# A change to a kernel

A Trainium2 kernel in Tile. Each change is traced through the code before it is run; then its result is given, and at the end why.

## The inputs

From the reference program:

~~~python
D_MODEL = 1024
BATCH = 1
SEQ = 1024
DEPTH = 2
EPS = 1e-6
ROPE_THETA = 10000.0
MASK_VALUE = -1e30
DN_HEADS = 4
DN_DK = 128
DN_DV = 128
DN_CONV = 4
DN_CHUNK = 64
SC_CHANNELS = 512
SC_CONV = 3
HG_HEADS = 4
HG_DK = 128
HG_DV = 128
HG_CHUNK = 64
SWA_PATTERNS = ((128, 1), (512, 4), (2048, 16))
SWA_HEADS = 4
SWA_DH = 128
FFN_HIDDEN = -(-8 * D_MODEL // (3 * 256)) * 256
DN_W = DN_HEADS * DN_DK
DN_VW = DN_HEADS * DN_DV
AB_SPLITS = (2 * DN_W + DN_VW, DN_VW, DN_HEADS, DN_HEADS, SC_CHANNELS, SC_CHANNELS, SC_CHANNELS)
AB_IN = sum(AB_SPLITS)
AB_OUT = DN_VW + SC_CHANNELS
HG_W = HG_HEADS * HG_DK
HG_VW = HG_HEADS * HG_DV
SWA_W = len(SWA_PATTERNS) * SWA_HEADS * SWA_DH
CD_SPLITS = (HG_W, HG_W, HG_VW, HG_VW, SWA_W, SWA_W, SWA_W)
CD_IN = sum(CD_SPLITS)
CD_OUT = HG_VW + SWA_HEADS * SWA_DH
N_EVEN = (DEPTH + 1) // 2
N_ODD = DEPTH // 2
kernel_name = 'hybrid_deltanet_shortconv_hgrn2_dilated_swa'
_drawn_inputs = setup_inputs
def setup_inputs(seed: int = 0) -> dict:
    key = jax.random.key(seed)
    keys = iter(jax.random.split(key, 24))
    f32 = jnp.float32
    def dense(shape, fan_in):
        return jax.random.normal(next(keys), shape, f32) * (fan_in ** -0.5)
    def gain(shape):
        return 1.0 + 0.02 * jax.random.normal(next(keys), shape, f32)
    x = jax.random.normal(next(keys), (BATCH, SEQ, D_MODEL), f32)
    norm_mix_g = gain((DEPTH, D_MODEL))
    norm_ffn_g = gain((DEPTH, D_MODEL))
    norm_final_g = gain((D_MODEL,))
    ab_w_in = dense((N_EVEN, D_MODEL, AB_IN), D_MODEL)
    dn_conv_w = dense((N_EVEN, DN_CONV, 2 * DN_W + DN_VW), DN_CONV)
    dn_a_log = jnp.log(jax.random.uniform(next(keys), (N_EVEN, DN_HEADS), f32, 1.0, 16.0))
    dt = jnp.exp(jax.random.uniform(next(keys), (N_EVEN, DN_HEADS), f32, math.log(1e-3), math.log(1e-1)))
    dn_dt_bias = dt + jnp.log(-jnp.expm1(-dt))
    dn_norm_g = gain((N_EVEN, DN_DV))
    sc_conv_w = dense((N_EVEN, SC_CONV, SC_CHANNELS), SC_CONV)
    ab_w_out = dense((N_EVEN, AB_OUT, D_MODEL), AB_OUT)
    cd_w_in = dense((N_ODD, D_MODEL, CD_IN), D_MODEL)
    hg_lower_bounds = 0.1 * jax.random.normal(next(keys), (N_ODD, HG_W), f32)
    hg_norm_g = gain((N_ODD, HG_DV))
    cd_w_out = dense((N_ODD, CD_OUT, D_MODEL), CD_OUT)
    ffn_w_gate = dense((DEPTH, D_MODEL, FFN_HIDDEN), D_MODEL)
    ffn_w_up = dense((DEPTH, D_MODEL, FFN_HIDDEN), D_MODEL)
    ffn_w_down = dense((DEPTH, FFN_HIDDEN, D_MODEL), FFN_HIDDEN)
    return {'x': x, 'norm_mix_g': norm_mix_g, 'norm_ffn_g': norm_ffn_g, 'norm_final_g': norm_final_g,
            'ab_w_in': ab_w_in, 'dn_conv_w': dn_conv_w, 'dn_a_log': dn_a_log, 'dn_dt_bias': dn_dt_bias,
            'dn_norm_g': dn_norm_g, 'sc_conv_w': sc_conv_w, 'ab_w_out': ab_w_out,
            'cd_w_in': cd_w_in, 'hg_lower_bounds': hg_lower_bounds, 'hg_norm_g': hg_norm_g,
            'cd_w_out': cd_w_out, 'ffn_w_gate': ffn_w_gate, 'ffn_w_up': ffn_w_up, 'ffn_w_down': ffn_w_down}
def setup_inputs(seed=0):
    import zlib
    import numpy as np
    out = dict(_drawn_inputs(seed))
    spreads = {}
    factors = {'norm_ffn_g': 3.262, 'norm_final_g': 2.998, 'dn_norm_g': 7.178, 'hg_norm_g': 8.0}
    for name, (base, spread) in spreads.items():
        noise = np.random.default_rng([zlib.crc32(name.encode()), seed]).standard_normal(out[name].shape)
        drawn = base * np.exp(spread * noise) if base else spread * noise
        out[name] = jnp.asarray(drawn.astype(out[name].dtype))
    for name, factor in factors.items():
        out[name] = (out[name] * factor).astype(out[name].dtype)
    return out
~~~

## The kernel

This version passes the check below. Parts that the changes do not touch are left out, as marked.

~~~python
from contextlib import ExitStack
import numpy as np
import concourse.bass as bass
import concourse.tile as tile
from concourse import mybir
from concourse._compat import with_exitstack
F32 = mybir.dt.float32
F32R = mybir.dt.float32r
I32 = mybir.dt.int32
AF = mybir.ActivationFunctionType
ALU = mybir.AluOpType
PSUM = bass.MemoryType.PSUM
DRAM = bass.MemoryType.DRAM
MULT, ADD, SUB, MAX, MIN = ALU.mult, ALU.add, ALU.subtract, ALU.max, ALU.min
P = 128
T_LEN = 1024
DM = 1024
KT = DM // P
NH = 2
HT = 512
ALL = slice(0, HT)
EPS = 1e-6
NEG = -1e30
NF = 22
# ... lines 25 to 30 stand in the diff
LV_SMALL = (1, 2, 4, 8, 16)
CX = 3 * P + P + 96
# ... lines 33 to 35 left out
    for layer in range(2):
        n += [("g", layer, f) for f in range(NF)] + [("u", layer, f) for f in range(NF)]
    return {k: i for i, k in enumerate(n)}
W_AT = weight_chunks()
@with_exitstack
def hybrid_trunk_kernel(ctx: ExitStack, tc: tile.TileContext, x_t, w_all, w_down, w_ba, vecs, c_f, c_i, c_rope, out):
    nc = tc.nc
    V, S, G, T = nc.vector, nc.scalar, nc.gpsimd, nc.tensor
    dma = nc.sync.dma_start
    def pool(name, side="left", space=None):
# ... lines 46 to 52 left out
    ring = ctx.enter_context(pool("ring", side="right"))
    const = ctx.enter_context(pool("const", side="right"))
    ps = ctx.enter_context(pool("ps", space=PSUM))
    dr = ctx.enter_context(pool("dr", space=DRAM))
# ... lines 57 to 69 left out
    def psg():
        return ps.tile([P, HT], F32, tag="g", name="psg", bufs=2)
    def psu():
        return ps.tile([P, HT], F32, tag="u", name="psu", bufs=3)
    def psm():
        return ps.tile([P, HT], F32, tag="m", name="psm", bufs=3)
    def split(hi, lo, src, eng=V):
        S.copy(hi, src)
        eng.tensor_tensor(lo, src, hi.bitcast(F32), op=SUB)
    def unit():
        return ring.tile([P, 2, DM], F32R, tag="w", name="w", bufs=4)
    def wload(*names, ahead=0):
        us = []
        for n in names:
            us.append(unit())
            raw = ring.tile([P, DM], F32, tag="raw", name="raw", bufs=2)
# ... lines 86 to 89 left out
    def wk(w, i):
        return tuple(w[i][:, z, :].rearrange("p (k c) -> p k c", k=KT) for z in range(2))
    def mm3(o, terms, first=True, last=True, **kw):
# ... lines 93 to 99 left out
    def proj(w, hn, order=range(KT), o=None, first=True, last=True):
        o = psu() if o is None else o
        mm3(o, [(w[0][:, k, :], w[1][:, k, :], hk(hn, 0, k), hk(hn, 1, k)) for k in order], first, last)
        return o
    def quarter(pool_=None, name="hn"):
        p, n = (hnp, 8) if pool_ is None else (pool_, 6)
        return tuple(p.tile([P, KH, HT], F32R, tag="hn", name=name + "hl"[z], bufs=n) for z in range(2))
# ... lines 107 to 109 left out
        def __init__(self, es):
            self.hp = es.enter_context(pool("trunk", side="right"))
            self.short = es.enter_context(ExitStack())
            self.p = self.short.enter_context(pool("tmp", side="right"))
            self.h = {}
            self.acc, self.sq = {}, {}
        def tmp(self, tag, shape=(HT,), bufs=1, dt=F32):
            return self.p.tile([P] + list(shape), dt, tag=tag, name=tag, bufs=bufs)
        def begin(self, half, src, ds=range(KT)):
# ... lines 119 to 126 left out
        def piece(self, half, d, eng=None, cols=ALL, n=None, alone=True):
# ... lines 128 to 141 left out
        def sums(self, half, cols=ALL):
# ... lines 143 to 155 left out
        def inverse(self, st, rows, n):
            T.transpose(st[:, P:P + n * 32], rows, ident[0:n * 32, 0:n * 32])
            v = self.tmp("v4", (4,), 2)[:, 0:n]
            V.tensor_copy(v, st[:, P:P + n * 32:32])
            return self.power(v)
# ... lines 161 to 164 left out
        def rms(self, half, cols=ALL):
            return self.inverse(*self.sums(half, cols))
# ... lines 167 to 185 left out
        def scale(self, half, row, pb, ks=range(KT)):
            for k in ks:
                h = self.at(half, k)
                V.scalar_tensor_tensor(h, h, vec[:, row + k:row + k + 1], pb, op0=MULT, op1=MULT)
        def norm(self, half, row, dg=None):
# ... lines 191 to 196 left out
    def splits(q, src, ks=((0, 2), (2, 4)), eng=V):
# ... lines 198 to 200 left out
        pb = tr.spread(dg)
        b11, b21 = quarter(), quarter()
# ... lines 203 to 207 left out
    class Up:
        def __init__(self, layer, left):
            self.layer, self.left, self.n = layer, left, 0
            self.hid = dr.tile([NH, NF, P, HT], F32, name=f"hid{layer}")
            self.ts = dr.tile([4, NF // 2, P, HT], F32, name=f"ts{layer}")
            self.sums_d = dr.tile([4, P, ND], F32, name=f"sd{layer}")
            self.tiles, self.mid, self.blocks, self.block = {}, {}, 0, None
            self.units = {f: {} for f in range(NF)}
# ... lines 216 to 225 stand in the diff
            i = self.n - 9
            return self.right.tile([P, 2, DM], F32R, tag=f"w{i % 6}", name="w", bufs=1) if i >= 0 and i % 6 < 2 else unit()
        def part(self, f, src, left, right, later=None, u=None):
            u = u or self.take()
# ... lines 230 to 236 left out
        def named(self, f, u, left, right):
            v = u.rearrange("p z (k c) -> p z k c", k=KT)
            for i, n in enumerate((left, right)):
                if n:
                    self.units[f][n] = tuple(v[:, z, i * KH:(i + 1) * KH] for z in range(2))
        def sums(self, a, b):
            s = self.left.tile([P, DM], F32, tag="s", name="ws", bufs=1)
            G.tensor_tensor(s[:, HT:], b[:, :HT], b[:, HT:], op=ADD)
            G.tensor_tensor(s[:, :HT], s[:, HT:], a[:, :HT], op=SUB)
            return s
        def sums_late(self, a, b, s):
            G.tensor_tensor(b[:, :HT], a[:, :HT], b[:, :HT], op=SUB)
            G.tensor_tensor(a[:, HT:], a[:, HT:], s[:, :HT], op=SUB)
        def part_a(self, f, a):
            self.part(f, a, "a11", "a12")
        def part_b(self, f, s):
            self.part(f, s, "s2", "s1")
        def part_c(self, f, b):
            self.part(f, b, "s3", "a22")
        def part_d(self, f, a):
            self.part(f, a, None, "s4")
        def prod(self, o, f, name, b, first=True, last=True, ks=range(KH)):
            w = self.units[f][name]
            mm3(o, [(w[0][:, k, :], w[1][:, k, :], b[0][:, k, :], b[1][:, k, :]) for k in ks], first, last,
                skip_group_check=True)
        def p1(self, f, b):
            self.x[f] = psu()
            self.prod(self.x[f], f, "a11", b)
        def p2(self, f, b, y):
            self.y[f] = y
            self.prod(y, f, "a12", b)
        def snap(self, f):
            g = self.g1[f] = self.gate()
            S.copy(g, self.x[f])
            return g
        def add11(self, f, g):
            V.tensor_tensor(g, g, self.y.pop(f), op=ADD)
# ... lines 274 to 277 left out
        def scratch(self, name):
            return self.snaps.tile([P, HT], F32, tag="kl", name=name, bufs=6)
        def p5(self, f, t1, z):
            self.z[f] = z
            self.prod(z, f, "s1", t1)
        def kept(self, left, name):
            if left:
                return self.scratch(name)
            return self.right.tile([P, HT], F32, tag="kr", name=name, bufs=2)
        def p6(self, f, t2):
            self.prod(self.x[f], f, "s2", t2, first=False)
            s = self.u2[f] = self.kept(f < 3, "u2")
            S.copy(s, self.x[f])
        def p7(self, f, t3):
            self.prod(self.x[f], f, "s3", t3, first=False)
        def add22(self, f):
            c = self.c22[f] = self.kept(f >= 3, "c22")
            S.copy(c, self.x[f])
            V.tensor_tensor(c, c, self.z[f], op=ADD)
# ... lines 297 to 354 left out
        def prepared(self, f, src, left, right, u=None):
            todo = []
            self.part(f, src, left, right, todo.append, u)
            return todo[0]
# ... lines 359 to 414 left out
        def last_pair(self, b11, b21, b22, t1, t2, t3, t4, hx):
# ... lines 416 to 418 left out
                return self.left.tile([P, DM], F32, tag="spare", name="raw", bufs=1)
            def other():
                return self.left.tile([P, DM], F32, tag="s", name="raw", bufs=1)
            def turn():
                return ring.tile([P, DM], F32, tag="raw", name="raw", bufs=2)
# ... lines 424 to 429 left out
                q = (p or hnp).tile([P, KH, HT], F32R, tag="hn", name="hidq", bufs=6 if p else 8)
# ... lines 431 to 483 left out
            self.end(f, t4, b22)
        def turn(self, tr, row, b11, b21, hx, close, left, right):
            def sub(eng, dst, x, y):
                eng.tensor_tensor(dst, x, y, op=SUB)
# ... lines 488 to 499 stand in the diff
            self.named(1, xu, "s2", "s1")
            self.part_a(0, g0)
            self.part_a(1, ga)
            self.part_a(2, w2)
# ... lines 504 to 506 left out
            low = self.prepared(0, s, "s2", "s1")
# ... lines 508 to 532 left out
            def high(t, src, cs=(lo, hi)):
                for c in cs:
                    S.copy(t[0][:, c, :], src[:, c, :])
            def rest(t, src):
                for c in (lo, hi):
                    sub(V, t[1][:, c, :], src[:, c, :], t[0][:, c, :].bitcast(F32))
# ... lines 539 to 596 left out
            low = self.prepared(3, a, "a11", "a12")
            self.end(0, t4, b22)
            low()
            s = self.sums(a, b)
            self.w3 = a, b, s
# ... lines 602 to 607 stand in the diff
        places = iter("hhxxxx" "hhhhxx" "hhxxxx" "hhhhxx" "hhxxxx" "xxhhhh")
        x = [up.bank, psm(), psm(), psm()]
        z = [psg(), psg(), psu(), psu()]
        def weights(src, n):
            w = unit()
            raw = ring.tile([P, DM], F32, tag="raw", name="raw", bufs=2)
# ... lines 614 to 619 left out
            q = p.tile([P, KH, HT], F32R, tag="hn", name="hidq", bufs=b)
# ... lines 621 to 624 left out
        def add(half, d, o, cols=ALL, done=True):
# ... lines 626 to 652 left out
        b1, b2 = slice(0, NK), slice(NK, NF)
# ... lines 654 to 662 left out
        for n, (w_src, _, banks, new, then) in enumerate(products):
# ... lines 664 to 710 left out
    def mixer_ab(hn, rb, hp, tr, first, later, second, close, wba):
# ... lines 712 to 722 left out
        tri, turn = masks[:, 0, :], masks[:, 1, :]
# ... lines 724 to 726 left out
        def lead(o, half, carry=None):
# ... lines 728 to 734 left out
        sums = psm()
# ... lines 736 to 752 left out
        def terms(i, ks, wz, hz, first=False, last=False):
# ... lines 754 to 758 left out
        terms(0, (0,), 0, 0, first=True)
# ... lines 760 to 762 left out
        terms(1, ka, 0, 0, first=True)
# ... lines 764 to 771 left out
        parts = tr.sums(0)
        os3.append(proj(wk(wvz, 0), hn[0], (0,), last=False))
        r = tr.inverse(*parts)
        u, raw = later
        S.copy(u[:, 0, :], raw)
        wvz.append(u)
        proj(wk(wvz, 0), hn[0], (1, 2, 3), os3[2], first=False, last=False)
        pb = tr.spread(r)
        proj(wk(wvz, 0), hn[0], range(KH, KT), os3[2], first=False)
# ... lines 781 to 795 left out
        proj(wk(wqk, 1), hn[1], range(1, KT), early[1, 1], first=False)
# ... lines 797 to 799 left out
        with ExitStack() as es:
# ... lines 801 to 880 left out
                        cs = fil.tile([P, 2 + T_LEN], F32, tag="cs", name="cs", bufs=1)
# ... lines 882 to 908 left out
            if True:
# ... lines 910 to 984 left out
                def step(u, i):
# ... lines 986 to 988 left out
                    elif k == "A" and waiting:
                        chunk_mats(*waiting.pop(0))
                for u in range(8):
# ... lines 992 to 1006 left out
                    waiting.append((h, half, kk, v))
# ... lines 1008 to 1229 left out
            work, left = small(), [0]
            def tick():
                left[0] -= 1
                if left[0] < 1:
                    left[0] = next(work, 1000)
            with tc.manual_schedule(engines={mybir.EngineType.PE}):
                left[0] = next(work)
# ... lines 1237 to 1243 stand in the diff
        scr_g = dr.tile([NH, 4, P, HT], F32, name="scr_g")
        SCALE = P ** -0.5
        with ExitStack() as es:
            def tl(tag, shape=(HT,), bufs=1):
                return wp.tile([P] + list(shape), F32, tag=tag, name=tag, bufs=bufs)
            def hl(tag, shape=(HT,), bufs=1):
                return hp.tile([P] + list(shape), F32, tag=tag, name=tag, bufs=bufs)
            def c4(ap):
                return ap.rearrange("p (c t) -> p c t", c=4)
            def v_rows(w, tick, dst, tts=range(8)):
                v = [u.rearrange("p z (k e) -> p z k e", k=KH) for u in w]
                for tt in tts:
                    half, j = divmod(tt, 4)
                    o = psu()
                    t = slice(j * P, (j + 1) * P)
                    mm3(o[:, 0:256], [(hk(hn[half], 0, k)[:, t], hk(hn[half], 1, k)[:, t], v[k // KH][:, 0, k % KH],
# ... lines 1260 to 1265 stand in the diff
            raw = vec[:, R_LB:R_LB + 4]
            V.tensor_tensor(e, raw, raw, op=SUB)
            S.activation(e, e, AF.Exp)
            V.reciprocal(s2, e)
# ... lines 1270 to 1275 left out
            G.memset(attn, 0.0)
            st, carry = hl("st", (3, P)), hl("carry", (P,))
            vts, raws = {}, {}
            def hgrn_v(pair, w, tick, tts=range(8)):
# ... lines 1280 to 1285 stand in the diff
            def hgrn_w(h):
# ... lines 1287 to 1304 stand in the diff
                t = hl("t", bufs=1)
                S.activation(t, b, AF.Exp, scale=-1.0)
# ... lines 1307 to 1335 left out
                def take(lev, od):
                    V.copy_predicated(ac, ci[:, lev, None, :].to_broadcast([P, 4, 32]), c4(od))
# ... lines 1338 to 1427 left out
                o = psg()
                for c in range(4):
                    T.transpose(o[:, c * P:(c + 1) * P], os_[:, c, :], ident)
                go = hl("e4", (4, P), 3)
# ... lines 1432 to 1454 stand in the diff
                def part(o, tt, ks):
                    t = slice(tt % 4 * P, tt % 4 * P + P)
                    mm3(o, [(hk(hn[tt // 4], 0, k)[:, t], hk(hn[tt // 4], 1, k)[:, t], v[k // 2][:, 0, k % 2],
                             v[k // 2][:, 1, k % 2]) for k in ks], ks[0] == 0, ks[-1] == KT - 1)
# ... lines 1459 to 1462 left out
                for tts in ((0, 1, 2), (3,), (4,), (5, 6, 7)):
                    os_ = [psu() for _ in tts]
                    for ks in ((range(0, 2), range(2, 4), range(4, 6), range(6, 8)) if len(tts) > 1 else (range(KT),)):
                        for tt, o in zip(tts, os_):
                            part(o, tt, ks)
# ... lines 1468 to 1491 stand in the diff
                sv = scr_v[p][:, h * P:(h + 1) * P]
                if p == 0:
                    dma(vp, sv.rearrange("(j i) d -> i j d", i=P))
                elif p == 1:
                    s4 = sv.rearrange("(b i r) d -> i b r d", b=2, r=4)
# ... lines 1497 to 1506 left out
            class Attend:
                def __init__(self, h, p, q, k, vp):
                    self.h, self.p, self.q, self.k, self.vp = h, p, q, k, vp
                    self.tiles = [1 + ((p == 0 and j > 0) or (p == 1 and j % 2 == 1)) for j in range(8)]
                    self.sc, self.pt, self.po = {}, {}, None
                    self.st = tl("stat", (8, 2), 3)
                def blocks(self, n):
                    a = 0
                    for j in (2 * n, 2 * n + 1):
                        m = self.tiles[j]
                        yield j, j % 4, m, slice(a, a + m * P)
                        a += m * P
                def scores(self, n):
                    if self.p == 2:
# ... lines 1521 to 1528 stand in the diff
                        nm = self.st[:, j, 0:1]
                        V.tensor_tensor_reduce(s[:, z], o[:, z], mk, -SCALE, 3e38, ADD, MIN, nm)
# ... lines 1531 to 1541 stand in the diff
                        z = slice(j * 64, (j + 1) * 64)
                        nm = self.st[:, j, 0:1]
                        V.tensor_tensor_reduce(s[:, z], o[:, z], swam2, -SCALE, 3e38, ADD, MIN, nm)
                        S.activation(s[:, z], s[:, z], AF.Exp, scale=-1.0, bias=nm, accum_out=self.st[:, j, 1:2])
# ... lines 1546 to 1606 left out
            def combine(h, g, ol, sums):
# ... lines 1608 to 1634 left out
                yield
                o = psu()
                for j in range(4):
                    T.transpose(o[:, j * P:(j + 1) * P], t[0][:, j, 0:P], ident)
# ... lines 1639 to 1645 stand in the diff
                    h, half = divmod(u, 2)
                    while have_c[0] <= h or have_v[0] <= h // 2:
# ... lines 1648 to 1664 stand in the diff
                        line[1][0].flip(line[1][1])
                    if line[0]:
                        line[0][0].outputs(line[0][1])
                    late[:] = [c for c in late if next(c, late) is None]
                    line = [line[1], nxt]
                    busy[0] = any(line) or bool(late)
# ... lines 1671 to 1717 stand in the diff
    mes = ExitStack()
    hp = mes.enter_context(pool("mix"))
    dma(vec, vecs)
    tr.begin(0, x_t[0], (0,))
    hn = [[quarter(), quarter()] for _ in range(NH)]
# ... lines 1723 to 1725 left out
        hi, lo = hk(hn[half], 0, d), hk(hn[half], 1, d)
        S.activation(hi, x, AF.Copy, scale=g)
        V.scalar_tensor_tensor(lo, x, g, hi.bitcast(F32), op0=MULT, op1=SUB)
    def second(step, r=[]):
# ... lines 1730 to 1741 left out
        u, raw = unit(), ring.tile([P, DM], F32, tag="raw", name="raw", bufs=2)
# ... lines 1743 to 1750 left out
    E = mybir.EngineType
    ordered = ExitStack()
    ordered.enter_context(tc.manual_schedule(engines={E.PE, E.DVE, E.Activation}))
    V.memset(rb[1], 0.0)
    warm = psg()
    for _ in range(4):
# ... lines 1757 to 1766 left out
    u, raw = w0
# ... lines 1768 to 1771 left out
    first = [[u], []]
    first[0].append(arrived(*w1))
    w0, w1 = coming(("ab", 8)), coming(("ab", 12))
    ring.tile([P, 24], F32, name="pad")
# ... lines 1776 to 1787 left out
        pb = tr.spread(dg)
# ... lines 1789 to 1792 left out
    def gain(half, d, cols=ALL):
        h = tr.at(half, d)[:, cols]
        S.activation(h, h, AF.Copy, scale=vec[:, R_FIN + d:R_FIN + d + 1])
    def scaled(half, cols, pb):
        for a, b in ((0, 4), (4, 6), (6, 8)) if cols.stop < HT else ((0, 2), (2, 4), (4, 6), (6, 8)):
            h = tr.h[half][a // KH][:, a % KH:a % KH + b - a, cols]
            V.tensor_tensor(h, h, pb[:, None, :].to_broadcast([P, b - a, pb.shape[1]]), op=MULT)
            dma(out[half, a:b, :, cols].rearrange("k p t -> p k t"), h)
    for layer in range(2):
# ... lines 1802 to 1811 stand in the diff
        for half in range(NH):
            steps = out_proj(("abo", "cdo")[layer], cat[layer][half], tr, residual[half],
                             (4, 5, 6, 7, 0, 1, 2, 3), half, hp)
            for d, _ in enumerate(steps):
                if half == 1 and d == 1:
                    dg = tr.rms(0)
                if half == 1 and d == 2:
                    b1 = norm_first(tr, row, dg)
# ... lines 1820 to 1826 left out
        es = ExitStack()
        nxt = []
# ... lines 1829 to 1850 left out
        hn, residual = nxt, hd[1]
# ... lines 1852 to 1871 left out
    rope = np.zeros((P, 2, T_LEN), np.float32)
# ... lines 1873 to 1878 left out
    ab, cd = i["ab_w_in"][0], i["cd_w_in"][0]
    cd = cols(cd, 52)
# ... lines 1881 to 1884 left out
    for layer in range(2):
        blocks += [cols(i["ffn_w_gate"][layer], NF), cols(i["ffn_w_up"][layer], NF)]
    w_all = np.concatenate(blocks, axis=0)
# ... lines 1888 to 1898 left out
def kernel(**inputs):
# ... lines 1900 to 1904 left out
    for i, a in enumerate(laid_out({k: np.asarray(v) for k, v in inputs.items()})):
        arrays[f"in_{i}_dram"] = a
        args.append(nc.dram_tensor(f"in_{i}_dram", a.shape, mybir.dt.from_np(a.dtype), kind="ExternalInput").ap())
    args.append(nc.dram_tensor("out_0_dram", (NH, KT, P, HT), F32, kind="ExternalOutput").ap())
# ... lines 1909 to 1913 left out
~~~

## The check

Each version is built for the chip and then run in the instruction-level simulator with its race detector on. The run must end, and the outputs must be finite and agree with the reference within bounds. A version can fail by a data race, a semaphore race, a deadlock, NaN or inf, wrong values, a read of memory that it has not written, or a refusal by the build. The simulator fills memory that was never written with NaN and refuses most reads of bytes that still belong to an earlier tile. Tile gives a tile its slot at its first write; tiles of one tag take their slots in the order in which the code first writes them, while other ready work may be reordered; a deadlock over slots is found when the kernel is built. The race detector takes semaphore waits and drains, with what follows from them, as order. Queue order serves between TensorE's matmuls and transposes, except in the row-tile case below; on another engine it does not order a compute instruction's write after an earlier compute instruction's read, whatever the distance. It also counts as data races, when nothing orders them, two engines on one PSUM bank and 32-partition quadrant, reads included; two matmuls from different row tiles of one tiling mode into one bank and quadrant; and two Pool instructions in which different Q7 cores both read or both write the same 16 partitions, the cores being counted from each operand's start partition. A wait on an engine's compute instruction covers its earlier compute instructions. Most reads of SBUF or PSUM bytes last written under another tensor's name are refused, padding included.

## Change 1, to the kernel above

~~~diff
--- before.py
+++ after.py
@@ -25,6 +25,7 @@
 KH = KT // 2
 ND = 4 * (NF // 2) * P
 SB = 256
+PATTERNS = (1, 2, 0)
 VGROUPS = ((8, 2), (10, 2), (40, 4), (44, 4), (48, 4))
 R_MIX, R_FFN, R_FIN, R_CONV, R_SC, R_DNG, R_HGG, R_LB, R_ADT, R_END = 0, 16, 32, 40, 88, 100, 101, 102, 106, 114
 C_ID, C_DIA, C_SEL, C_SWA, C_SW2, C_TRI, C_DM, C_RM, C_END = 0, 128, 160, 168, 424, 552, 680, 808, 1320
@@ -216,10 +217,12 @@
             self.x, self.y, self.z, self.u2, self.g1, self.c22 = {}, {}, {}, {}, {}, {}
             self.snaps = self.right = None
             self.late, self.lead, self.lead_w = [], [], []
+        def source(self, kind, f):
+            return w_all[W_AT[kind, self.layer, f]]
         def raw(self, kind, f, spare=False):
             t = self.left.tile([P, DM], F32, tag="spare", name="raw", bufs=1) if spare else \
                 ring.tile([P, DM], F32, tag="raw", name="raw", bufs=2)
-            dma(t, w_all[W_AT[kind, self.layer, f]])
+            dma(t, self.source(kind, f))
             return t
         def take(self):
             self.n += 1
@@ -488,12 +491,12 @@
             xa = hx.tile([P, 2, DM], F32, tag="hn", name="xa", bufs=6)
             xu = hx.tile([P, 2, DM], F32R, tag="hn", name="xu", bufs=6)
             for i, kind in enumerate("gu"):
-                dma(xa[:, i, :], w_all[W_AT[kind, self.layer, 1]])
+                dma(xa[:, i, :], self.source(kind, 1))
             ga, sa = xa[:, 0, :], xa[:, 1, :]
             w2 = self.raw("g", 2, True)
             u0, g0 = (ring.tile([P, DM], F32, tag="raw", name="raw", bufs=2) for _ in range(2))
-            dma(g0, w_all[W_AT["g", self.layer, 0]])
-            dma(u0, w_all[W_AT["u", self.layer, 0]])
+            dma(g0, self.source("g", 0))
+            dma(u0, self.source("u", 0))
             V.tensor_tensor(sa[:, HT:], sa[:, :HT], sa[:, HT:], op=ADD)
             sub(V, sa[:, :HT], sa[:, HT:], ga[:, :HT])
             split(xu[:, 0, :], xu[:, 1, :], sa)
@@ -602,6 +605,271 @@
             self.gate11(2)
             self.end(1, t4, b22)
             self.block_load()
+            return b22, t3, t4
+    class Local(Up):
+        def __init__(self, left):
+            self.left, self.n = left, 0
+            self.qk = [dr.tile([2, P, T_LEN], F32, name=f"qk{f}") for f in range(12)]
+            self.b12 = dr.tile([P, KH, HT], F32, name="b12")
+            self.units = {f: {} for f in range(13)}
+            self.x, self.y, self.z, self.u2, self.g1, self.c22 = {}, {}, {}, {}, {}, {}
+            self.snaps = self.right = None
+            self.adds, self.stores = [], []
+        def source(self, kind, f):
+            p, h = PATTERNS[f // 4], f % 4
+            return w_all[W_AT["cd", (16 if kind == "g" else 28) + p * 4 + h]]
+        def take(self):
+            self.n += 1
+            if self.n >= 9 and (self.n - 9) % 5 == 0:
+                return self.right.tile([P, 2, DM], F32R, tag="w", name="w", bufs=1)
+            return unit()
+        def block(self, name="c"):
+            return self.right.tile([P, HT], F32, tag="c", name=name, bufs=3)
+        def rope(self, f, i, half, c, src=None):
+            src = c if src is None else src
+            r = (None, 4, 16)[PATTERNS[f // 4]]
+            t = slice(half * HT, (half + 1) * HT)
+            sw = self.right.tile([P, HT], F32, tag="sw", name="sw", bufs=2)
+            S.copy(sw[0:64], src[64:128])
+            S.copy(sw[64:128], src[0:64])
+            G.tensor_tensor(sw, sw, self.table[:, 1, t], op=MULT)
+            self.flush()
+            c = self.block() if c is None else c
+            V.tensor_tensor(c, src, self.table[:, 0, t], op=MULT)
+            def add():
+                z = self.right.tile([P, HT], F32, tag="z", name="z", bufs=3)
+                a, b, d = c, sw, z
+                if r:
+                    a, b = (y.rearrange("p (i r) -> p i r", r=r) for y in (a, b))
+                    d = d.rearrange("p (r i) -> p i r", r=r)
+                V.tensor_tensor(d, a, b, op=ADD)
+                self.stores.append(lambda: dma(self.qk[f][i, :, t], z))
+            self.adds.append(add)
+        def flush(self):
+            if self.stores:
+                self.stores.pop(0)()
+            if self.adds:
+                self.adds.pop(0)()
+        def rope11(self, f):
+            self.rope(f, 0, 0, self.g1.pop(f))
+        def rope22(self, f):
+            self.rope(f, 1, 1, self.c22.pop(f))
+        def add22(self, f):
+            c = self.c22[f] = self.block()
+            S.copy(c, self.x[f])
+            V.tensor_tensor(c, c, self.z[f], op=ADD)
+        def kept(self, left, name):
+            return self.scratch(name)
+        def end21(self, f, t4):
+            x = self.x[f]
+            self.prod(x, f, "a22", t4, first=False)
+        def rope21(self, f):
+            x = self.x.pop(f)
+            self.rope(f, 1, 0, None, x)
+        def end12(self, f, b22):
+            z = self.z[f]
+            self.prod(z, f, "s4", b22, first=False)
+            del self.units[f]
+        def add12(self, f):
+            h = self.u2[f]
+            V.tensor_tensor(h, h, self.z.pop(f), op=ADD)
+        def rope12(self, f):
+            self.rope(f, 0, 1, self.u2.pop(f))
+        def run(self, tr, row, b11, b21, hx, close, left, right):
+            E = mybir.EngineType
+            with tc.manual_schedule(engines={E.PE, E.DVE, E.Activation, E.Pool, E.SP}):
+                b22, t3, t4 = self.turn(tr, row, b11, b21, hx, close, left, right)
+                t1, t2 = self.t12
+                for f in range(3, 12):
+                    self.pair(f, b11, b21, b22, t1, t2, t3, t4)
+                self.add22(11)
+                self.end21(11, t4)
+                self.rope22(11)
+                self.rope21(11)
+                for i, raw in enumerate(self.back):
+                    c = slice(2 * i, 2 * i + 2)
+                    split(t1[0][:, c, :], t1[1][:, c, :], raw.rearrange("p (k t) -> p k t", k=2))
+                self.end12(11, b22)
+                self.add12(11)
+                self.rope12(11)
+                while self.adds or self.stores:
+                    self.flush()
+            return [t1, b22], self.lead_w
+        def pair(self, f, b11, b21, b22, t1, t2, t3, t4):
+            n = f + 1
+            last = n == 12
+            self.p1(f, b11)
+            self.add22(f - 1)
+            if not last:
+                an = self.raw("g", n, n % 3 == 1)
+            else:
+                raws = [ring.tile([P, DM], F32, tag="raw", name="raw", bufs=2),
+                        self.left.tile([P, DM], F32, tag="spare", name="raw", bufs=1)]
+                for raw, j in zip(raws, (4, 0)):
+                    dma(raw, w_all[W_AT["cd", j]])
+            self.part_c(f, self.b)
+            self.rope22(f - 1)
+            self.p2(f, b21, psm())
+            g = self.snap(f)
+            if f in (3, 4):
+                self.rope11(2) if f == 3 else self.rope12(1)
+            self.end21(f - 1, t4)
+            self.add11(f, g)
+            self.rope11(f)
+            self.end12(f - 1, b22)
+            self.rope21(f - 1)
+            self.part_d(f, self.a)
+            if not last:
+                bn = self.raw("u", n, n % 3 == 2)
+            self.p6(f, t2)
+            self.add12(f - 1)
+            if not last:
+                self.part_a(n, an)
+            self.rope12(f - 1)
+            self.p5(f, t1, psg())
+            if f == 3:
+                self.rope12(0)
+            if not last:
+                s = self.sums(an, bn)
+                self.part_b(n, s)
+                self.sums_late(an, bn, s)
+                self.a, self.b = an, bn
+            else:
+                self.lead_w = [unit(), unit()]
+                for u, raw in zip(self.lead_w, raws):
+                    split(u[:, 0, :], u[:, 1, :], raw)
+                self.back = [ring.tile([P, DM], F32, tag="raw", name="raw", bufs=2) for _ in range(2)]
+                for i, raw in enumerate(self.back):
+                    dma(raw.rearrange("p (k t) -> p k t", k=2), self.b12[:, 2 * i:2 * i + 2, :])
+            self.p7(f, t3)
+        def turn(self, tr, row, b11, b21, hx, close, left, right):
+            def sub(eng, dst, x, y):
+                eng.tensor_tensor(dst, x, y, op=SUB)
+            xa = hx.tile([P, 2, DM], F32, tag="hn", name="xa", bufs=6)
+            xu = hx.tile([P, 2, DM], F32R, tag="hn", name="xu", bufs=6)
+            for i, kind in enumerate("gu"):
+                dma(xa[:, i, :], self.source(kind, 1))
+            ga, sa = xa[:, 0, :], xa[:, 1, :]
+            w2 = self.raw("g", 2, True)
+            u0, g0 = (ring.tile([P, DM], F32, tag="raw", name="raw", bufs=2) for _ in range(2))
+            dma(g0, self.source("g", 0))
+            dma(u0, self.source("u", 0))
+            V.tensor_tensor(sa[:, HT:], sa[:, :HT], sa[:, HT:], op=ADD)
+            sub(V, sa[:, :HT], sa[:, HT:], ga[:, :HT])
+            split(xu[:, 0, :], xu[:, 1, :], sa)
+            self.named(1, xu, "s2", "s1")
+            self.part_a(0, g0)
+            self.part_a(1, ga)
+            self.part_a(2, w2)
+            s = self.sums(g0, u0)
+            sub(G, u0[:, :HT], g0[:, :HT], u0[:, :HT])
+            sub(G, g0[:, HT:], g0[:, HT:], s[:, :HT])
+            low = self.prepared(0, s, "s2", "s1")
+            self.p1(0, b11)
+            parts = tr.sums(1)
+            y = self.y[0] = psg()
+            self.prod(y, 0, "a12", b21, last=False, ks=(0,))
+            dg = tr.inverse(*parts)
+            low()
+            self.prod(y, 0, "a12", b21, first=False, ks=(1, 2, 3))
+            pb = tr.spread(dg)
+            self.p1(1, b11)
+            self.p2(1, b21, psg())
+            self.p1(2, b11)
+            self.p2(2, b21, psm())
+            tr.short.close()
+            self.snaps = left("snaps")
+            (a0, b0), (a1, b1) = tr.h[0], tr.h[1]
+            lo, hi = slice(0, 2), slice(2, 4)
+            t1, b22 = quarter(name="t1"), quarter(name="b22")
+            t2, t3, t4 = quarter(hx, "t2"), quarter(hx, "t3"), quarter(hx, "t4")
+            self.t12 = t1, t2
+            def comb(t, dst, x, y, between=lambda: None):
+                for c in (lo, hi):
+                    sub(V, dst[:, c, :], x[:, c, :], y[:, c, :])
+                    high(t, dst, (c,))
+                    if c is lo:
+                        between()
+            def high(t, src, cs=(lo, hi)):
+                for c in cs:
+                    S.copy(t[0][:, c, :], src[:, c, :])
+            def rest(t, src):
+                for c in (lo, hi):
+                    sub(V, t[1][:, c, :], src[:, c, :], t[0][:, c, :].bitcast(F32))
+            tr.scale(1, row, pb, (0,))
+            g = [self.snap(0)]
+            low = self.prepared(0, u0, "s3", "a22")
+            s = self.left.tile([P, DM], F32, tag="s", name="ws", bufs=1)
+            sub(G, s[:, HT:], ga[:, HT:], sa[:, :HT])
+            tr.scale(1, row, pb, (1, 2, 3))
+            dma(self.b12, a1)
+            comb(t1, a0, a1, a0)
+            low()
+            u1 = self.raw("u", 1)
+            tr.scale(1, row, pb, range(KH, KT))
+            low = self.prepared(0, g0, None, "s4")
+            low()
+            u2 = self.raw("u", 2)
+            sub(G, u1[:, :HT], ga[:, :HT], u1[:, :HT])
+            rest(t1, a0)
+            self.p5(0, t1, psm())
+            self.p5(1, t1, psm())
+            g.append(self.snap(1))
+            comb(t2, a0, b1, a0)
+            rest(t2, a0)
+            self.add11(0, g[0])
+            g.append(self.snap(2))
+            high(b22, b1)
+            V.tensor_tensor(sa[:, HT:], u2[:, :HT], u2[:, HT:], op=ADD)
+            sub(V, sa[:, :HT], sa[:, HT:], w2[:, :HT])
+            low = self.prepared(2, sa, "s2", "s1")
+            sub(G, w2[:, HT:], w2[:, HT:], sa[:, :HT])
+            sub(G, u2[:, :HT], w2[:, :HT], u2[:, :HT])
+            self.p6(0, t2)
+            comb(t3, a1, b1, a1, low)
+            self.p6(1, t2)
+            rest(t3, a1)
+            self.p5(2, t1, psg())
+            low = self.prepared(1, u1, "s3", "a22")
+            comb(t4, b0, b0, a0, low)
+            self.p6(2, t2)
+            rest(t4, b0)
+            rest(b22, b1)
+            close()
+            self.right = right("local")
+            us = self.take()
+            self.table = self.right.tile([P, 2, T_LEN], F32, name="rope")
+            dma(self.table, c_rope)
+            self.p7(0, t3)
+            self.add22(0)
+            self.p7(1, t3)
+            self.add22(1)
+            self.add11(1, g[1])
+            low = self.prepared(1, s, None, "s4", us)
+            low()
+            self.add11(2, g[2])
+            a = self.raw("g", 3)
+            self.end21(0, t4)
+            self.rope11(0)
+            self.end12(0, b22)
+            self.part(2, u2, "s3", "a22")
+            b = self.raw("u", 3)
+            self.part(2, w2, None, "s4")
+            self.rope21(0)
+            self.add12(0)
+            self.part(3, a, "a11", "a12")
+            s = self.sums(a, b)
+            self.end21(1, t4)
+            self.rope22(0)
+            self.end12(1, b22)
+            self.part_b(3, s)
+            self.sums_late(a, b, s)
+            self.rope21(1)
+            self.add12(1)
+            self.rope22(1)
+            self.p7(2, t3)
+            self.a, self.b = a, b
+            self.rope11(1)
             return b22, t3, t4
     def down(layer, up, tr, hx, hr, src, step, after):
         NK = NF // 2
@@ -1237,7 +1505,7 @@
                 short_conv(tick)
                 for _ in work:
                     pass
-    def mixer_cd(hn, hp, second, close):
+    def mixer_cd(hn, hp, qkd, wf):
         catd = cat[1]
         scr_v = dr.tile([3, T_LEN, HT], F32, name="scr_v")
         scr_o = dr.tile([4, 2, T_LEN, 132], F32, name="scr_o")
@@ -1260,6 +1528,7 @@
                                        v[k // KH][:, 1, k % KH]) for k in range(KT)])
                     dst(tt, o[:, 0:256])
                     tick(0.5)
+            wp = es.enter_context(pool("swa", side="right"))
             lb, omlb = hl("lb", (4,)), hl("omlb", (4,))
             es2 = hl("lbe", (8,))
             e, s2 = es2[:, 0:4], es2[:, 4:8]
@@ -1280,6 +1549,8 @@
                 def put(tt, o):
                     half, j = divmod(tt, 4)
                     if j == 0:
+                        while pair and done_c[0] < 3 + half:
+                            next(hg_chain)
                         vts[pair, half] = hl(f"vt{half}", (4, 256))
                     S.copy(vts[pair, half][:, j, :], o)
                 v_rows(w, tick, put, tts)
@@ -1287,18 +1558,24 @@
                 return wload(("cd", 4 + h), ("cd", h))
             def hgrn_vw(pair):
                 return wload(("cd", 8 + pair * 2), ("cd", 9 + pair * 2))
+            def halves_of(w, half, tick):
+                o = proj(w, hn[half], range(KH), last=False)
+                tick(0.5)
+                return proj(w, hn[half], range(KH, KT), o, first=False)
             def hgrn_fq(h, w, tick, halves=range(NH)):
                 for half in halves:
+                    while done_c[0] < 2 * h + half - 2:
+                        next(hg_chain)
                     b, q = raws[h, half] = hl("b", bufs=3), hl("q", bufs=3)
-                    o = proj(wk(w, 0), hn[half])
+                    o = halves_of(wk(w, 0), half, tick)
                     with tc.high_priority(offset=200):
                         V.tensor_scalar(b, o, -44.0, None, op0=MAX)
-                    tick(1)
-                    o = proj(wk(w, 1), hn[half])
+                    tick(0.5)
+                    o = halves_of(wk(w, 1), half, tick)
                     S.activation(q, o, AF.Tanh, scale=0.5)
                     with tc.high_priority(offset=200):
                         V.scalar_tensor_tensor(q, q, 1.0, o, op0=ADD, op1=MULT)
-                    tick(1)
+                    tick(0.5)
             def hgrn(h, half, states):
                 b, q = raws[h, half]
                 kk = hl("kk", bufs=2)
@@ -1432,23 +1709,19 @@
                 V.tensor_scalar(go, c4(o), vec[:, R_HGG:R_HGG + 1], 0.5, op0=MULT, op1=MULT)
                 dma(scr_g[half, h].rearrange("p (c t) -> p c t", c=4), go)
                 yield
-            def hgrn_gates():
+            def hgrn_gates(tick):
                 ws = [wload(("cd", 12 + 2 * i), ("cd", 13 + 2 * i)) for i in range(2)]
-                for half in range(NH):
-                    for h in range(4):
-                        oc = hl("e4", bufs=3)
+                for h in range(4):
+                    for half in range(NH):
+                        while done_c[0] <= 2 * h + half:
+                            next(hg_chain, None)
+                        oc = hl("oc", bufs=2)
                         dma(oc, scr_g[half, h])
-                        xg = hl("e4", bufs=3)
-                        S.activation(xg, proj(wk(ws[h // 2], h % 2), hn[half]), AF.Tanh, scale=0.5)
+                        xg = hl("xg", bufs=2)
+                        S.activation(xg, halves_of(wk(ws[h // 2], h % 2), half, tick), AF.Tanh, scale=0.5)
                         V.scalar_tensor_tensor(xg, xg, 1.0, oc, op0=ADD, op1=MULT)
                         dma(catd[half][h], xg)
-                        yield
-            def in_order(p, half, ap):
-                if p == 0:
-                    return ap[:, half * HT:(half + 1) * HT]
-                if p == 1:
-                    return ap.rearrange("p (r i) -> p i r", r=4)[:, half * P:(half + 1) * P, :]
-                return ap.rearrange("p (r i) -> p i r", r=16)[:, half * 32:(half + 1) * 32, :]
+                        tick(0.5)
             def swa_v(p, tick):
                 w = wload(*(("cd", 40 + p * 4 + i) for i in range(4)))
                 v = [u.rearrange("p z (k e) -> p z k e", k=2) for u in w]
@@ -1468,24 +1741,16 @@
                         tick(0.75 if len(tts) > 1 else 1)
                     for tt, o in zip(tts, os_):
                         put(tt, o)
-            def swa_qk(h, p, tick):
-                w = wload(("cd", 16 + p * 4 + h), ("cd", 28 + p * 4 + h))
-                r = (None, 4, 16)[p]
+            def swa_qk(h, p):
                 qk = [tl("q", (T_LEN,), 2), tl("k", (T_LEN,), 2)]
-                for half in range(NH):
-                    s = slice(half * HT, (half + 1) * HT)
-                    for i, z in enumerate(qk):
-                        o = proj(wk(w, i), hn[half])
-                        sw = tl("sw", bufs=2)
-                        S.copy(sw[0:64], o[64:128])
-                        S.copy(sw[64:128], o[0:64])
-                        d = in_order(p, half, z)
-                        V.tensor_tensor(sw, sw, rope[:, 1, s], op=MULT)
-                        V.tensor_tensor(o, o, rope[:, 0, s], op=MULT)
-                        if p:
-                            o, sw = (y.rearrange("p (i r) -> p i r", r=r) for y in (o, sw))
-                        V.tensor_tensor(d, o, sw, op=ADD)
-                        tick(1)
+                src = qkd[PATTERNS.index(p) * 4 + h]
+                dma(qk[1], src[1])
+                if p < 2:
+                    dma(qk[0], src[0])
+                else:
+                    for b in range(2):
+                        dma(qk[0].rearrange("p (r b i) -> p b r i", b=2, i=32)[:, b],
+                            src[0].rearrange("p (b r i) -> p b r i", b=2, i=32)[:, b])
                 return qk
             def values(h, p):
                 vp = tl("vp", (8, P), 2)
@@ -1521,8 +1786,13 @@
                         return self.short_scores() if n == 0 else None
                     o = psm()
                     for j, jj, m, z in self.blocks(n):
-                        T.matmul(o[:, z], self.q[:, j * P:(j + 1) * P], self.k[:, (j - m + 1) * P:(j + 1) * P],
-                                 start=True, stop=True)
+                        if self.p:
+                            q, k = (y.rearrange("p (b r i) -> p r b i", b=2, r=4)[:, j // 2] for y in (self.q, self.k))
+                            T.matmul(o[:, z].rearrange("p (b i) -> p b i", b=m), q[:, j % 2, :], k[:, 0:m, :],
+                                     start=True, stop=True)
+                        else:
+                            T.matmul(o[:, z], self.q[:, j * P:(j + 1) * P], self.k[:, (j - m + 1) * P:(j + 1) * P],
+                                     start=True, stop=True)
                     s = self.sc[n] = tl("sc", bufs=2)
                     for j, jj, m, z in self.blocks(n):
                         mk = swam if m == 2 else swam[:, P:]
@@ -1531,11 +1801,12 @@
                         S.activation(s[:, z], s[:, z], AF.Exp, scale=-1.0, bias=nm, accum_out=self.st[:, j, 1:2])
                 def short_scores(self):
                     o = psm()
+                    k = self.k.rearrange("p (b r i) -> p r b i", b=2, r=16)
                     for j in range(8):
                         for e in range(2):
-                            t = slice(j * P + e * 64, j * P + e * 64 + 64)
-                            c = (j ^ e) * 64
-                            T.matmul(o[e * 64:(e + 1) * 64, c:c + 64], self.q[:, t], self.k[:, t],
+                            r, c = j * 2 + e, (j ^ e) * 64
+                            T.matmul(o[e * 64:(e + 1) * 64, c:c + 64].rearrange("p (b i) -> p b i", b=2),
+                                     self.q[:, r * 64:(r + 1) * 64], k[:, r],
                                      start=True, stop=True, tile_position=(0, e * 64))
                     s = self.sc = tl("sc", bufs=2)
                     for j in range(8):
@@ -1639,7 +1910,10 @@
                 go = tl("sw", bufs=2)
                 S.copy(go, o)
                 dma(catd[g][4 + h], go)
-            done_c, have_c, have_v = [0], [0], [0]
+            done_c, have_c, have_v, diag = [0], [0], [0], []
+            for i in range(2):
+                diag.append(tl(f"dp{i}", (256,)))
+                G.memset(diag[i], 0.0)
             def chain():
                 states = {}
                 for u in range(8):
@@ -1648,17 +1922,23 @@
                         yield
                     yield from hgrn(h, half, states)
                     done_c[0] = u + 1
-            ready, late, diag = [], [], []
+            late, wanted, heads = [], [], []
+            def head():
+                h, p = wanted.pop(0)
+                heads.append([Attend(h, p, *swa_qk(h, p), values(h, p)), 0])
             def local():
                 line = [None, None]
                 while True:
                     nxt = None
-                    if ready:
-                        a, n = ready[0]
-                        nxt = (a, n)
-                        ready[0][1] += 1
+                    if not heads and wanted:
+                        head()
+                    if heads:
+                        a, n = nxt = tuple(heads[0])
+                        heads[0][1] += 1
+                        if n == 2 and wanted:
+                            head()
                         if n == 3:
-                            ready.pop(0)
+                            heads.pop(0)
                     if nxt:
                         nxt[0].scores(nxt[1])
                     if line[1]:
@@ -1671,47 +1951,46 @@
                     yield
             busy = [False]
             hg_chain, loc = chain(), local()
-            acc = [0.0]
+            credit = [0.0, 0.0]
             def tick(cost):
-                acc[0] += cost
-                if acc[0] >= 1:
-                    acc[0] -= 1
+                credit[0] = min(credit[0] + 1.6 * cost, 3.0)
+                credit[1] += 1.25 * cost
+                while credit[0] >= 1 and have_c[0] * 2 > done_c[0]:
+                    credit[0] -= 1
+                    next(hg_chain, None)
+                while credit[1] >= 1:
+                    credit[1] -= 1
                     next(loc)
-                    next(hg_chain, None)
-            def feed_hgrn():
-                if have_c[0] < 4 and done_c[0] >= 2 * have_c[0] - 1:
-                    hgrn_fq(have_c[0], hgrn_w(have_c[0]), tick)
-                    have_c[0] += 1
-                if have_v[0] < 2 and done_c[0] >= 4 * have_v[0]:
-                    hgrn_v(have_v[0], hgrn_vw(have_v[0]), tick)
-                    have_v[0] += 1
-            wf, wv = hgrn_w(0), hgrn_vw(0)
+            def fq(h, halves=range(NH)):
+                if h not in fqs:
+                    fqs[h] = hgrn_w(h)
+                hgrn_fq(h, fqs[h], tick, halves)
+                have_c[0] = h + 1
+            def attend(p):
+                wanted.extend((h, p) for h in range(4))
+            fqs = {0: wf}
+            wv = hgrn_vw(0)
             for half in range(NH):
                 hgrn_fq(0, wf, tick, (half,))
-                if half == 0:
-                    second()
-                    close()
-                    wp = es.enter_context(pool("swa", side="right"))
-                    rope = tl("rope", (2, T_LEN))
-                    dma(rope, c_rope)
-                    for i in range(2):
-                        diag.append(tl(f"dp{i}", (256,)))
-                        G.memset(diag[i], 0.0)
                 hgrn_v(0, wv, tick, range(half * 4, half * 4 + 4))
-            have_c[0] = have_v[0] = 1
-            for p in (1, 2, 0):
-                swa_v(p, tick)
-                feed_hgrn()
-                for h in range(4):
-                    q, k = swa_qk(h, p, tick)
-                    ready.append([Attend(h, p, q, k, values(h, p)), 0])
-                    feed_hgrn()
-            gates = hgrn_gates()
-            while done_c[0] < 8:
-                next(hg_chain, None)
-            for _ in gates:
-                tick(1)
-            while ready or busy[0]:
+                have_c[0] = have_v[0] = 1
+            swa_v(1, tick)
+            attend(1)
+            fq(1)
+            fq(2, (0,))
+            wv = hgrn_vw(1)
+            hgrn_v(1, wv, tick, range(4))
+            have_v[0] = 2
+            swa_v(2, tick)
+            attend(2)
+            hgrn_v(1, wv, tick, range(4, 8))
+            fq(2, (1,))
+            fq(3, (0,))
+            swa_v(0, tick)
+            attend(0)
+            fq(3, (1,))
+            hgrn_gates(tick)
+            while wanted or heads or busy[0]:
                 next(loc)
     es = ExitStack()
     tr = Trunk(es)
@@ -1802,10 +2081,15 @@
         if layer == 0:
             mixer_ab(hn, rb, hp, tr, first, later, second, es.close, wba)
         else:
-            dg1 = tr.rms(1)
+            with ExitStack() as fes:
+                hx = fes.enter_context(pool("hx"))
+                loc = Local(fes.enter_context(pool("sums")))
+                b1 = hn[0]
+                h1, wf = loc.run(tr, R_MIX + KT, *b1, hx, es.close, lambda n: fes.enter_context(pool(n)),
+                                 lambda n: fes.enter_context(pool(n, side="right")))
             mes = ExitStack()
             hp = mes.enter_context(pool("mix"))
-            mixer_cd(hn, hp, lambda: hn.append(tr.norm(1, R_MIX + KT, dg1)), es.close)
+            mixer_cd([b1, h1], hp, loc.qk, wf)
         es = ExitStack()
         tr = Trunk(es)
         row = R_FFN + layer * KT
~~~

### Trace

1. The hunks in order.
 - `PATTERNS = (1, 2, 0)` is added. `source` factors out the weight address in `Up.raw` and `Up.turn`.
 - `Local(Up)` is new: DRAM `qk`, `b12`; tags `w`, `c`, `sw`, `z`, `kl`, `rope`, `hn`, `s`, `spare`, `raw`; all three PSUM tags.
 - `mixer_cd` takes `qkd, wf`; `wp` opens early; `while done_c` guards appear.
 - Projections split into `halves_of`. Gates use tags `oc` and `xg`.
 - `swa_qk` becomes loads. Both score paths take new views.
 - `head`, `wanted`, `credit` and a new feed order replace the old driver.
 - The layer loop runs `Local.run`.

2. Does `source` move an address for the FFN? It returns `w_all[W_AT[kind, self.layer, f]]`, the old expression. Closed.

3. Is the algebra of `Local` right? `sums` gives s1 = a21+a22 and s2 = s1-a11; `sums_late` gives s3 = a11-a21 and s4 = a12-s2. `x` holds a11·b11; `p6` adds s2·t2, `p7` adds s3·t3, `end21` adds a22·t4. `z` is s1·t1, and `end12` adds s4·b22. In `turn`, t1 = b12-b11, t2 = b22-t1, t3 = b22-b12, t4 = b21-t2. With a12·b21 in `y`, these are Winograd's seven products. Destinations: g half 0 → `rope(f,0,0)`, u half 1 → `(1,1)`, u half 0 → `(1,0)`, g half 1 → `(0,1)`. Chunks 16.. are q and 28.. are k, so the index `i` agrees.
 For f=1, `s[:, HT:] = ga[:, HT:] - sa[:, :HT]` is s4 before `sa` is refilled for f=2.

4. Weight slots: four ring units plus one right `w` at n = 9, 14, 19, ... n=9 is `us`, taken after `self.right` opens. n=14 is `part_c(3)`; n=9's reader `end12(1)` is earlier. n=10 finds n=7's slot, last read by `p6(2)`, earlier. Middle: n=19 is `part_d(4)`, and n=14 ended at `end21(3)`. Last: f=11 has a=44, b=45, c=46, d=47. The two lead units replace 43 (`end12(10)`, done) and 45 (`p5(11)`, done). No unit waits for a later reader on a manually ordered engine.

5. Raw slots: g4 takes `spare` after `part(2, w2)`; u4 takes ring after `part_c(3)`; g5 follows `part_d(3)`; u5 takes `spare` after `part_d(4)`. In pair(11), u11 is in `spare` (11%3 = 2), and the new `spare` load is written in code before `part_c(f, self.b)` reads u11. Is that a cycle? The load stands on SP only. `part_c` runs on Activation and DVE; u11's own load was issued in pair(10), and no store placed behind the blocked load is needed before `part_c`. Thus SP waits and the readers proceed.

6. The `hn` slots in `hx`: xa, xu, t2, t3 fill six, and t4 needs xa and xu. `xu` ends at `p6(1)`; `xa` ends with the f=2 split, called as `low` in `comb(t3, ...)`. Both precede `comb(t4, ...)`. `hnp`: b11, b21, t1, b22 make eight.

7. PSUM: `psu` holds x0, x1, x2; x3 follows `rope21(0)`, x4 follows `rope21(1)`, x5 follows `rope21(2)`. `psg`: z2 follows `add11(0)`; z3 follows `add11(1)`. `psm`: z0, z1 and y2 are live; y3 follows `add11(2)`. GpSimd touches `sw`, `table` and weights, all SBUF; the Trainium skill's PSUM page forbids it PSUM, and the x read in `rope21` is on Activation and DVE.

8. Rope queues: `flush` runs before each push, so one add and one store are pending at most. `sw` has two slots (pending and new); `c` has three: at `rope21(1)` the live ones are c22[1] and the freed slots of the two flushed ropes. `kl` has six: three gates and three u2. Snap(3) comes after rope11(0)'s add was flushed, and u2[3] after g2's add. The final `while` drains everything, so every `qk` block is written.

9. `b12`: `dma(self.b12, a1)` follows the scaling of k 0..3 and precedes the overwrite of a1 in `comb(t3, ...)`, a tracked WAR. `back` restores t1 after `p5(11)`. `[t1, b22]` is half 1. Whether h of half 0 is already scaled when layer 1 begins rests on left-out lines.

10. Space: `local` holds 8192+6144+4096+6144+8192 = 32768 bytes. It opens after `close()` frees the trunk, whose h alone is 2·8·2048 = 32768. The snaps, hx and sums tags and sizes match those named for the FFN. In `mixer_cd`, `rope` leaves (8 KiB) while `oc` and `xg` add 8 KiB.

11. Layouts: each stored half is (r i), so DRAM is (b r i). For p=1, j is r=j//2, b=j%2, and m is j%2+1, so `k[:, 0:m, :]` matches the old contiguous slice. For p=2 q is reloaded as (r b i), and `k[:, r]` gives the same 64 keys in the same order. The DMA views step partitions only in dim 0, as the skill's DMA page requires.

12. Driver: `fq(2, (0,))` sets `have_c[0] = 3` with only `raws[2, 0]` present. Can the chain enter u=5 before `fq(2, (1,))`? From done=3: `hgrn_v(1)` first part costs 2, swa_v(2) costs 8, second part 2; at 1.6 this is about 19 steps for two whole units, plus residual credit. The old driver spread eight units over about ninety ticks, near eleven per unit. The yields are left out; nothing printed shows an overrun. Vt slots: pair 1 waits for done ≥ 3 and ≥ 4, after units 2 and 3. b and q: done ≥ k-2 keeps three live. Gates wait for their own unit, so `scr_g` is written first.

13. `local`: q and k have two slots, and the next head is prefetched at n=2. The third head's vp is written three steps after the first's last scores, whose outputs come two steps after. Splitting `proj` holds one psu over a tick; PE is not manually ordered there, so later matmuls can finish it.

14. Weighing: no certain fault was found. The riskiest new access is the `spare` load before `part_c(11)`, closed by the fact that only SP waits; next is `raws[2, 1]`, which depends on hidden yields. The forecast is a pass.

Verdict before the run: it passes the check (chance of passing: 73 in 100).

### Result

The version deadlocked.

~~~text
DeadlockException: Deadlock detected!
Tile w_13075 (needed by I-13078, InstTensorCopy from kernel.py::78) is waiting for a slot of tag 'w' (without tag= or offset=, a tile's tag is its name) of pool 'ring' (bufs=4); all of that tag's slots are held by w_12442, w_12447, w_12737, w_12742.
Tile raw_13086 (needed by I-13087, InstDMACopy from kernel.py::88) is waiting for a slot of tag 'raw' (without tag= or offset=, a tile's tag is its name) of pool 'ring' (bufs=2); all of that tag's slots are held by raw_13076, raw_13081.
Tile cm0_15550 (needed by I-15551, InstDMACopy from kernel.py::1882) is waiting for a slot of tag 'cm0' (without tag= or offset=, a tile's tag is its name) of pool 'swa' (bufs=1); all of that tag's slots are held by cm0_15358.
Tile oc_15507 (needed by I-15508, InstDMACopy from kernel.py::1719) is waiting for a slot of tag 'oc' (without tag= or offset=, a tile's tag is its name) of pool 'mix' (bufs=2); all of that tag's slots are held by oc_15306, oc_15386.
Tile k_14590 (needed by I-14591, InstDMACopy from kernel.py::1747) is waiting for a slot of tag 'k' (without tag= or offset=, a tile's tag is its name) of pool 'swa' (bufs=2); all of that tag's slots are held by k_13993, k_14356.
Tile q_14589 (needed by I-14592, InstDMACopy from kernel.py::1752) is waiting for a slot of tag 'q' (without tag= or offset=, a tile's tag is its name) of pool 'swa' (bufs=2); all of that tag's slots are held by q_13992, q_14355.
If the tiles on a line above must be live at the same time, raise bufs= for their tag or give some of them another tag.
  line 2193, in kernel: with _tile.TileContext(nc) as tc:
~~~

## Trying a fix

Tag `w` of `ring` has four slots. `w_13075`, with `raw_13076`, `raw_13081` and `raw_13086` after it, fits only a load of at least three names: the four-name `wload` of `swa_v(2, tick)`. The holders are two two-name loads: likely `hgrn_w(2)` (`w_12442`, `w_12447`) and `hgrn_vw(1)` (`w_12737`, `w_12742`). Their last readers, `hgrn_v(1, wv, tick, range(4, 8))` and `fq(2, (1,))`, are written after `swa_v(2, tick)`. Those matmuls open `psu` tiles that must follow `swa_v`'s own, which need the missing weights: a cycle. The `raw` line belongs to this load; `q`, `k`, `cm0`, `oc` likely queue behind it. The change's split feed order set it off. `swa_v(0, tick)` between the halves of `fq(3)` repeats it. Every earlier pair must be finished before each `swa_v`; more slots would cost SBUF.

~~~diff
--- before.py
+++ after.py
@@ -1978,16 +1978,13 @@
             attend(1)
             fq(1)
-            fq(2, (0,))
+            fq(2)
             wv = hgrn_vw(1)
-            hgrn_v(1, wv, tick, range(4))
+            hgrn_v(1, wv, tick)
             have_v[0] = 2
             swa_v(2, tick)
             attend(2)
-            hgrn_v(1, wv, tick, range(4, 8))
-            fq(2, (1,))
-            fq(3, (0,))
+            fq(3)
             swa_v(0, tick)
             attend(0)
-            fq(3, (1,))
             hgrn_gates(tick)
             while wanted or heads or busy[0]:
~~~

Each `swa_v` now finds all four units with their last readers already written, so no slot waits for later code. The guards still end: `fq(2)` needs `done_c` 2 and 3, `hgrn_v(1)` 3 and 4, `fq(3)` 4 and 5, each reachable with the `have_c` and `have_v` then set. For `fq(1)`, `fq(2)`, `fq(3)` and `hgrn_v(1)`, `raws` and `vts` are complete before their flags rise. No tile is added. A fault hidden behind the build's refusal, in the new layouts or `Local`, remains the main risk. Chance of passing: 71 in 100.

The patched version passed the check.

The run confirms that the new order removes the `w` cycle; the patched version was not run on a chip. The patch cures the fault. It gives up placing half of `fq(2)`, `fq(3)` and `hgrn_v(1)` behind a `swa_v`. The reorder at `swa_v(0, tick)` was not tested alone. "Fits only a load of at least three names" is false: `hgrn_gates` runs two two-name loads in succession; only the code order points to `swa_v(2)`.

## Why change 1 failed

Tiles of one tag are first written in code order, as the check states, so a reader whose `psu` tile stands behind a blocked job cannot free that job's slots. Before the change, `feed_hgrn` called `hgrn_fq` and `hgrn_v` whole, after a `swa_v` or after a head, so no such pair stayed held across a four-name load. The opening loop over `wf` and `wv` holds four units but requests no fifth inside.

On a chip. The build stops while the instructions are being ordered, so no program exists and nothing reaches a chip.

The trace in hindsight. Step 4 counted ring units only inside `Local`, and step 12 took the new driver order but asked about `raws`, the `vt`, `b` and `q` slots, `scr_g` and the pace of the chain, not about `w`. No step counted `w` across the new feed order, although 2 + 2 + 4 against `bufs=4` was printed in full. `fq(3, (0,))` held across `swa_v(0, tick)` gives 2 + 4, also above four; that second place was not run alone.

Step 13's remark holds for its own case, since the second half of `halves_of` writes a `psu` tile that already has its slot. It does not extend to `hgrn_v(1, wv, tick, range(4, 8))` or `fq(2, (1,))`, whose matmuls need `psu` tiles that come later in code. Step 14's forecast of a pass was false.

Step 12's doubt about `raws[2, 1]` is answered by the message. Scheduling is done on leaving the `TileContext`, and the waiting `oc` tile shows that tracing had passed into `hgrn_gates`; a chain that ran ahead would have stopped earlier with a missing key at `b, q = raws[h, half]`. The patched version cannot run ahead in this way, since `have_c[0]` becomes 3 only after both halves are written.

To carry over. When a change splits a job so that its weights are read again after another job, add up the ring units held across that job and those it needs at once, against `bufs`. Where the sum is above `bufs`, check whether the late readers need a tile of a tag that the blocked job must write first, or wait for that job in some other way.
